# A change to a kernel

A Trainium2 kernel in Tile. Each change is traced through the code before it is run; then its result is given, and at the end why.

## The inputs

From the reference program:

~~~python
D_MODEL = 1024
BATCH = 1
SEQ = 1024
DEPTH = 1
DEC_BATCH = 8
DEC_SEQ = 4
PAST_LEN = 4096
PAGE_SIZE = 128
ATTN_WIDTH = D_MODEL // 2
HEAD_DIM = 64
N_HEADS = ATTN_WIDTH // HEAD_DIM
N_KV_HEADS = 2
GROUP = N_HEADS // N_KV_HEADS
KV_WIDTH = N_KV_HEADS * HEAD_DIM
WINDOW = 128
POOL_WIDTH = D_MODEL - ATTN_WIDTH
POOL_WINDOWS = (2, 4, 8, 16)
N_POOL_GROUPS = len(POOL_WINDOWS)
POOL_GROUP_WIDTH = POOL_WIDTH // N_POOL_GROUPS
POOL_STATE = max(POOL_WINDOWS) - 1
IN_WIDTH = ATTN_WIDTH + 2 * KV_WIDTH + POOL_WIDTH
MIX_WIDTH = ATTN_WIDTH + POOL_WIDTH
D_FF = ((8 * D_MODEL + 3 * 256 - 1) // (3 * 256)) * 256
PLE_DIM = 256
EPS = 1e-6
kernel_name = "hymba_pool_swa_sink_decoder_step"
_drawn_inputs = setup_inputs
def setup_inputs(seed: int = 0) -> dict:
    key = jax.random.key(seed)
    ks = jax.random.split(key, 24)
    f32 = jnp.float32
    def nrm(k, shape, scale):
        return jax.random.normal(k, shape, f32) * scale
    def gain(k, shape):
        return 1.0 + 0.1 * jax.random.normal(k, shape, f32)
    return {
        "x_prompt": nrm(ks[0], (BATCH, SEQ, D_MODEL), 1.0),
        "x_sample": nrm(ks[1], (DEC_BATCH, DEC_SEQ, D_MODEL), 1.0),
        "p_prompt": nrm(ks[2], (DEPTH, BATCH, SEQ, PLE_DIM), 1.0),
        "p_sample": nrm(ks[3], (DEPTH, DEC_BATCH, DEC_SEQ, PLE_DIM), 1.0),
        "cache_k": nrm(ks[4], (DEPTH, DEC_BATCH, WINDOW, N_KV_HEADS, HEAD_DIM), 1.0),
        "cache_v": nrm(ks[5], (DEPTH, DEC_BATCH, WINDOW, N_KV_HEADS, HEAD_DIM), 1.0),
        "state_pool": nrm(ks[6], (DEPTH, DEC_BATCH, POOL_STATE, POOL_WIDTH), 1.0),
        "norm_mix_pre": gain(ks[7], (DEPTH, D_MODEL)),
        "norm_mix_post": gain(ks[8], (DEPTH, D_MODEL)),
        "norm_ffn_pre": gain(ks[9], (DEPTH, D_MODEL)),
        "norm_ffn_post": gain(ks[10], (DEPTH, D_MODEL)),
        "w_in": nrm(ks[11], (DEPTH, D_MODEL, IN_WIDTH), D_MODEL ** -0.5),
        "w_out": nrm(ks[12], (DEPTH, MIX_WIDTH, D_MODEL), MIX_WIDTH ** -0.5),
        "attn_sinks": nrm(ks[13], (DEPTH, N_HEADS), 0.5),
        "w_pool": nrm(ks[14], (DEPTH, N_POOL_GROUPS, POOL_GROUP_WIDTH, POOL_GROUP_WIDTH), POOL_GROUP_WIDTH ** -0.5),
        "pool_scale": gain(ks[15], (DEPTH, POOL_WIDTH)),
        "w_gate": nrm(ks[16], (DEPTH, D_MODEL, D_FF), D_MODEL ** -0.5),
        "w_up": nrm(ks[17], (DEPTH, D_MODEL, D_FF), D_MODEL ** -0.5),
        "w_down": nrm(ks[18], (DEPTH, D_FF, D_MODEL), D_FF ** -0.5),
        "w_ple": nrm(ks[19], (DEPTH, PLE_DIM, D_MODEL), PLE_DIM ** -0.5),
        "w_ple_gate": nrm(ks[20], (DEPTH, D_MODEL, D_MODEL), D_MODEL ** -0.5),
    }
def setup_inputs(seed=0):
    import zlib
    import numpy as np
    out = dict(_drawn_inputs(seed))
    spreads = {}
    factors = {'attn_sinks': 8.0}
    for name, (base, spread) in spreads.items():
        noise = np.random.default_rng([zlib.crc32(name.encode()), seed]).standard_normal(out[name].shape)
        drawn = base * np.exp(spread * noise) if base else spread * noise
        out[name] = __import__('jax').numpy.asarray(drawn.astype(out[name].dtype))
    for name, factor in factors.items():
        out[name] = (out[name] * factor).astype(out[name].dtype)
    return out
~~~

## The kernel

This version passes the check below. Parts that the changes do not touch are left out, as marked.

~~~python
from contextlib import ExitStack
import numpy as np
import concourse.bass as bass
import concourse.tile as tile
from concourse import mybir
from concourse._compat import with_exitstack
from concourse.masks import make_identity
F32 = mybir.dt.float32
F32R = mybir.dt.float32r
AF = mybir.ActivationFunctionType
ALU = mybir.AluOpType
AX = mybir.AxisListType
P = 128
D = 1024
KC = D // P
SEQ = 1024
NDEC, DSEQ = 8, 4
T = SEQ + NDEC * DSEQ
G = 3
N = T // G
NS = (N,) * G
OFF = tuple(N * g for g in range(G + 1))
NX = N
TB = 4
WIN = 128
NB = SEQ // WIN
PW = (2, 4, 8, 16)
PST = 15
FFC = 22
SLAB = 2
NSLAB = FFC // SLAB
AHEAD = 5
LOOK = 4
PLE = 256
EPS = 1e-6
NEG = -1.0e30
UPRE = 16
UEXT = PST + DSEQ
ULEN = UPRE + SEQ + NDEC * UEXT
W_PAIRS = 4
W_RAW = 3
WARM = 8
A_SLOTS = 27
@with_exitstack
def trunk_kernel(
    ctx: ExitStack,
    tc: tile.TileContext,
    x,
    p,
    w_in,
    w_out_a,
    w_out_b,
    w_pool,
    w_gu,
    w_dn,
    w_pg,
    w_ple,
# ... lines 58 to 65 left out
    cv,
    st,
    y_o,
    kp_o,
# ... lines 70 to 75 left out
):
    nc = tc.nc
    te, ve, se, ge = nc.tensor, nc.vector, nc.scalar, nc.gpsimd
    cpool = ctx.enter_context(tc.tile_pool(name="cpool", bufs=1))
    wpool = ctx.enter_context(tc.tile_pool(name="wpool", bufs=1))
    apool = ctx.enter_context(tc.tile_pool(name="apool", bufs=1))
    spool = ctx.enter_context(tc.tile_pool(name="spool", bufs=2))
    psum = ctx.enter_context(tc.tile_pool(name="psum", bufs=8, space=bass.MemoryType.PSUM))
    dpool = ctx.enter_context(tc.tile_pool(name="dpool", bufs=1, space=bass.MemoryType.DRAM))
    cnt = [0]
    def nm(s):
        cnt[0] += 1
        return f"{s}{cnt[0]}"
    def act_tile(shape, dt=F32, s="a"):
        return apool.tile(shape, dt, tag="a", bufs=A_SLOTS, name=nm(s))
    def half(g, dt=F32, s="h"):
        return act_tile([P, 4, NS[g]], dt, s)
    pinned = [False]
    def mt(out, src):
        ins = te.transpose(out, src, ident)
        if pinned[0]:
            tc.keep_in_program_order(ins)
    def mm(*args, **kw):
        ins = te.matmul(*args, **kw)
        if pinned[0]:
            tc.keep_in_program_order(ins)
    def bank():
        return psum.tile([P, 512], F32, tag="b", name=nm("b"))
    def tmp(n, s="t", dt=F32):
        return spool.tile([P, n], dt, tag="tmp", bufs=6, name=nm(s), padded_shape=[P, NX])
    def const(shape, src=None, s="c", dt=F32):
        t = cpool.tile(shape, dt, name=nm(s))
        if src is not None:
            nc.scalar.dma_start(t, src)
        return t
    gn = const([P, 4, KC], gains)
    psc, skp, skd = const([P, 4]), const([P, 8]), const([P, 2])
    ident = const([P, P])
    make_identity(nc, ident)
    ones = const([P, P])
    ge.memset(ones, 1.0)
    ones_r = const([P, P], dt=F32R)
    ge.tensor_copy(ones_r, ones)
    epst = const([P, 1])
    ge.memset(epst, EPS)
    plan = []
    fixed = [False]
    def fix(ins):
        if fixed[0]:
            tc.keep_in_program_order(ins)
    def split(hi, lo, src):
        fix(se.copy(hi, src))
        fix(ve.tensor_tensor(lo, src, hi.bitcast(F32), op=ALU.subtract))
    raws, pairs = {}, {}
    def w_load(j):
        if j >= len(plan) or j in raws:
            return
        src, shape = plan[j]
        t = wpool.tile(shape, F32, tag="wr", bufs=W_RAW, name=nm("wr"))
        nc.sync.dma_start(t, src)
        raws[j] = t
    def w_tile(shape, s):
        return wpool.tile(shape, F32R, tag="wp", bufs=2 * W_PAIRS, name=nm(s))
    def w_split(j, home=None):
        if j >= len(plan) or j in pairs:
            return
        w_load(j)
        shape = plan[j][1]
        hi, lo = (home(shape, F32R) if home else w_tile(shape, s) for s in ("wh", "wl"))
        split(hi, lo, raws[j])
        pairs[j] = (hi, lo)
    def weights(j, ahead=W_PAIRS - 1):
        for i in range(j, j + ahead + 1):
            w_split(i)
            w_load(i + 1)
        return pairs[j]
    def add_plan(src, shape):
        plan.append((src, shape))
        return len(plan) - 1
    U0 = [add_plan(w_in[6 + c], [P, KC, P]) for c in range(4)]
    WK = add_plan(w_in[0], [P, KC, P])
    WV = add_plan(w_in[1], [P, KC, P])
    WQ = [add_plan(w_in[2 + c], [P, KC, P]) for c in range(4)]
    WOP = [add_plan(w_out_a[1, j], [P, 4, 256]) for j in range(2)]
    WOA, WO = [], []
    for _ in range(2):
        WOA.append([add_plan(w_out_a[0, j], [P, 4, 256]) for j in range(2)])
        WO.append([None] * 4 + [add_plan(w_out_b[m], [P, KC, P]) for m in range(4)])
    WALK = [(s, (2,)) for s in range(AHEAD)]
    WALK += [(s, (0, 1, 2)) for s in range(AHEAD, NSLAB)]
    WALK += [(s, (0, 1)) for s in range(AHEAD)]
    ITEMS = []
    def item(kind, *js):
        ITEMS.append((kind, js))
        return len(ITEMS) - 1
    def direct_item(src, shape):
        return item("direct", add_plan(src, shape))
    WGU, WD = [], []
    for s, gs in WALK:
        pairs_of = []
        for i in range(SLAB):
            c = SLAB * s + i
            jg = direct_item(w_gu[c, 0], [P, KC, P])
            if 0 not in gs:
                ju = direct_item(w_gu[c, 1], [P, KC, P])
            if i == 0 and WD:
                last_s = WALK[len(WD) - 1][0]
                WD[-1] = [direct_item(w_dn[last_s, j], [P, SLAB, 512]) for j in range(2)]
            if 0 in gs:
                ju = direct_item(w_gu[c, 1], [P, KC, P])
            js = item("sums", ITEMS[jg][1][0], ITEMS[ju][1][0]) if 0 in gs else None
            pairs_of.append((jg, ju, js))
        WGU.append(pairs_of)
        WD.append(None)
    WPE = [[], []]
    def plan_ple(n, m):
        wp = direct_item(w_ple[m // 4], [P, 2, 512]) if m % 4 == 0 else WPE[n][-1][0]
        WPE[n].append((wp, direct_item(w_pg[m], [P, KC, P])))
    FIRST = 1
    for m in range(FIRST):
        plan_ple(0, m)
    WD[-1] = [direct_item(w_dn[WALK[-1][0], j], [P, SLAB, 512]) for j in range(2)]
    for m in range(FIRST, KC):
        plan_ple(0, m)
    PAIRS = ((1, 0), (3, 2), (5, 4), (7, 6))
    W1 = {a: WPE[0][a] if a == KC - 1 else None for a, _ in PAIRS}
    wp1 = WPE[0][-1][0]
    wp0 = None
    for a in (5, 3, 1):
        if a == 3:
            wp0 = item("home", add_plan(w_ple[0], [P, 2, 512]))
        W1[a] = (wp0 if a < 4 else wp1), direct_item(w_pg[a], [P, KC, P])
    W2 = {}
    for a, b in PAIRS:
        ja = ITEMS[W1[a][1]][1][0] if a == 1 else add_plan(w_pg[a], [P, KC, P])
        jb = add_plan(w_pg[b], [P, KC, P])
        if a == 5:
            wp0 = item("home", add_plan(w_ple[1], [P, 2, 512]))
        W2[a] = wp0, item("half", jb), item("sums", ja, jb)
    made = {}
    def need(k, ahead=LOOK):
        for i in range(len(made), min(k + ahead + 1, len(ITEMS))):
            kind, js = ITEMS[i]
            if kind in ("direct", "home"):
                w_split(js[0], act_tile if kind == "home" else None)
                made[i] = pairs[js[0]]
            elif kind == "half":
                w_load(js[0])
                t = w_tile([P, KC, P], "w2")
                made[i] = t[:, 0:4, :], t[:, 4:8, :]
                split(*made[i], raws[js[0]][:, 4:8, :])
            else:
                for j in js:
                    w_load(j)
                made[i] = w_sums(*(raws[j] for j in js))
            for kind, js in ITEMS[i + 1 : i + 3]:
                for j in js:
                    w_load(j)
        return made[k]
    def gemm(ps, ops, start=True, stop=True):
        last = len(ops) - 1
        for i, (wh, wl, xh, xl) in enumerate(ops):
            mm(ps, wh, xh, start=start and i == 0, stop=False)
            mm(ps, wh, xl, start=False, stop=False)
            mm(ps, wl, xh, start=False, stop=stop and i == last)
    def ops8(w, xs):
        wh, wl = w
        return [
            (wh[:, k, :], wl[:, k, :], xs[k // 4][0][:, k % 4, :], xs[k // 4][1][:, k % 4, :])
            for k in range(KC)
        ]
    def rstd_steps(acc):
        n = acc.shape[1]
        w = n // TB
        sm = bank()
        for i in range(TB):
            mm(sm[:w, i : i + 1], acc[:, i * w : (i + 1) * w], ones[:, 0:1], start=True, stop=True)
        sd = spool.tile([P, TB], F32, tag="sd", name=nm("sd"))
        se.activation(sd[:w], sm[:w, :TB], AF.Sqrt, bias=epst[:w], scale=1.0 / D)
        ve.reciprocal(sd[:w], sd[:w])
        hl = spool.tile([P, 2, TB], F32R, tag="hl", name=nm("hl"))
        ve.tensor_copy(hl[:w, 0], sd[:w])
        ve.tensor_tensor(hl[:w, 1], sd[:w], hl[:w, 0].bitcast(F32), op=ALU.subtract)
        dgs = []
        for h in range(2):
            dg = tmp(n, "dg", F32R)
            ve.tensor_tensor(
                dg[:w].rearrange("p (i k) -> p i k", k=w),
                ident[:w, :w].unsqueeze(1).to_broadcast([w, TB, w]),
                hl[:w, h].bitcast(F32).unsqueeze(2).to_broadcast([w, TB, w]),
                op=ALU.mult,
            )
            dgs.append(dg)
        yield 6, 14
        ps = bank()
        for h in range(2):
            mm(ps[:, :n], ones_r[:w, :], dgs[h][:w], start=h == 0, stop=h == 1)
        return ps[:, :n]
    def acc_tile(g):
        return spool.tile([P, NS[g]], F32, tag=f"acc{g}", bufs=1, name=nm("acc"))
    def sum_halves(sqs, g):
        a, b = sqs
        ve.tensor_tensor(a, a, b, op=ALU.add)
        ve.tensor_tensor(a[:, 0:2, :], a[:, 0:2, :], a[:, 2:4, :], op=ALU.add)
        acc = acc_tile(g)
        ve.tensor_tensor(acc, a[:, 0, :], a[:, 1, :], op=ALU.add)
        return acc
    def bc4(r):
        return r.unsqueeze(1).to_broadcast([P, 4, r.shape[1]])
    def load(dst, src):
        tc.keep_in_program_order(nc.sync.dma_start(dst, src))
    tc.keep_in_program_order(se.activation(const([P, 1]), epst, AF.Sqrt))
    warm = bank()
    for _ in range(WARM):
        te.matmul(warm[:, :P], ones, ones, start=True, stop=True)
    xr = {}
    def x_load(g, h, n=1):
        xr[g, h] = half(g, s="xr")
        for c in range(0, 4, 4 // n):
            cs = slice(c, c + 4 // n)
            k = slice(4 * h + c, 4 * h + c + 4 // n)
            load(xr[g, h][:, cs, :], x[:, k, OFF[g] : OFF[g + 1]])
# ... lines 298 to 310 left out
    def x_squares(g):
        sqs = [xr[g, h] for h in range(2)]
        for t in sqs:
            fix(se.activation(t, t, AF.Square))
        acc1[g] = sum_halves(sqs, g)
    def u_load(c, h):
        j = U0[c]
        if h == 0:
            shape = plan[j][1]
            raws[j] = act_tile(shape) if c == 3 else wpool.tile(shape, F32, tag="wr", bufs=W_RAW, name=nm("wr"))
        load(raws[j][:, 4 * h : 4 * h + 4, :], plan[j][0][:, 4 * h : 4 * h + 4, :])
    def u_split(c, h):
        j = U0[c]
        if h == 0:
            pairs[j] = w_tile(plan[j][1], "wh"), w_tile(plan[j][1], "wl")
        split(*(t[:, 4 * h : 4 * h + 4, :] for t in pairs[j]), raws[j][:, 4 * h : 4 * h + 4, :])
# ... lines 327 to 353 left out
    for dst, src in ((psc, pscale), (skp, sink_p), (skd, sink_d)):
        load(dst, src)
    wpl = wpool.tile([P, 4, P], F32, tag="wr", bufs=W_RAW, name="wpl")
    nc.sync.dma_start(wpl, w_pool)
    mixp, mixa = [None] * G, [None] * G
    def mix_tiles(g):
        return half(g, F32R, "mh"), half(g, F32R, "ml")
# ... lines 361 to 369 left out
    def toks(a, g):
        lo, hi = UPRE + OFF[g], UPRE + min(SEQ, OFF[g + 1])
        parts = [(a[:, lo:hi], slice(0, hi - lo))]
        if hi - lo < NS[g]:
            d = a[:, UPRE + SEQ : ULEN].rearrange("p (b t) -> p b t", t=UEXT)
            parts.append((d[:, :, PST:], slice(hi - lo, NS[g])))
        return parts
    def like(a, v):
        return a.rearrange("p (b t) -> p b t", t=DSEQ) if len(v.shape) == 3 else a
# ... lines 379 to 383 left out
    def u_decode(c):
        return us[c][:, UPRE + SEQ : ULEN].rearrange("p (b t) -> p b t", t=UEXT)
    def u_prod(c, g, h):
        if h == 0:
            ups[c, g] = bank()
        ps = ups[c, g][:, : NS[g]]
        wh, wl = pairs[U0[c]]
        xh, xl = xs[g][h]
        for k in range(4):
            mm(ps, wh[:, 4 * h + k, :], xh[:, k, :], start=h == 0 and k == 0, stop=False)
            mm(ps, wh[:, 4 * h + k, :], xl[:, k, :], start=False, stop=False)
        for k in range(4):
            mm(ps, wl[:, 4 * h + k, :], xh[:, k, :], start=False, stop=h == 1 and k == 3)
    def u_evict(c, g):
        for v, cols in toks(us[c], g):
            ve.tensor_tensor(v, like(ups[c, g][:, cols], v), like(r1[g][:, cols], v), op=ALU.mult)
    def u_norm(steps, g):
        try:
            next(steps)
        except StopIteration as e:
            se.copy(acc1[g], e.value)
            r1[g] = acc1[g]
# ... lines 406 to 464 left out
    def u_mix(c):
        for g in range(G):
            ps = bank()
            hi, lo = mixp[g][0][:, c, :], mixp[g][1][:, c, :]
            gemm(ps[:, : NS[g]], [(wplh[:, c, :], wpll[:, c, :], hi, lo)])
            gc = psc[:, c : c + 1]
            se.activation(hi, ps[:, : NS[g]], AF.Identity, scale=gc)
            ve.scalar_tensor_tensor(lo, ps[:, : NS[g]], gc, hi.bitcast(F32), op0=ALU.mult, op1=ALU.subtract)
# ... lines 473 to 502 left out
        ps = bank()
# ... lines 504 to 507 left out
    ps = bank()
# ... lines 509 to 514 left out
        at = lo_tok
# ... lines 516 to 526 left out
    def softmax(t, nh, scale, sk, nsk):
        mx = spool.tile([P, nh], F32, tag="mx", name=nm("mx"))
        ve.tensor_reduce(mx, t, axis=AX.X, op=ALU.max)
        nmx = spool.tile([P, nh], F32, tag="nmx", name=nm("nmx"))
        ve.scalar_tensor_tensor(nmx, mx, -scale, nsk, op0=ALU.mult, op1=ALU.min)
        es = spool.tile([P, nh], F32, tag="es", name=nm("es"))
        ve.tensor_tensor(es, sk, nmx, op=ALU.add)
        se.activation(es, es, AF.Exp)
        sm = spool.tile([P, nh], F32, tag="sm", name=nm("sm"))
# ... lines 536 to 539 left out
        ve.tensor_tensor(sm, sm, es, op=ALU.add)
        ve.reciprocal(sm, sm)
        nk = t.shape[2]
        ge.tensor_tensor(t, t, sm.unsqueeze(2).to_broadcast([P, nh, nk]), op=ALU.mult)
    def m4(i):
        return am[:, i, :].unsqueeze(1).to_broadcast([P, 4, WIN])
    def v4(a):
        return a.rearrange("p (c k) -> p c k", k=WIN)
# ... lines 548 to 588 left out
        for n, (pt, at) in enumerate(parts):
# ... lines 590 to 604 left out
    NK = NDEC * WIN + NDEC * DSEQ
# ... lines 606 to 632 left out
    def dvalues(kv, pt, o):
        cols = slice(64 * kv, 64 * kv + 64)
        for b in range(NDEC):
            mm(o[cols, :P], cvt[:, b, cols], pt[:, b, :], start=b == 0, stop=False)
        mm(o[cols, :P], vdec[:, cols], pt[: NDEC * DSEQ, 8, :], start=False, stop=True)
    def out_pool(m, g):
        wh, wl = weights(WOP[m // 2], 1)
        cols = slice((m % 2) * P, (m % 2 + 1) * P)
        ps = bank()
        hi, lo = mixp[g]
        gemm(ps[:, : NS[g]], [(wh[:, k, cols], wl[:, k, cols], hi[:, k, :], lo[:, k, :]) for k in range(4)])
        se.copy(ys[g][0][:, m, :], ps[:, : NS[g]])
    acc = [acc_tile(g) for g in range(G)]
    def squares_into(acc_g, src, first):
        if first:
            se.activation(acc_g, src, AF.Square)
        else:
            sq = tmp(src.shape[-1], "sq")
            se.activation(sq, src, AF.Square)
            ve.tensor_tensor(acc_g, acc_g, sq, op=ALU.add)
    def out_attn(m, g):
        wh, wl = weights(WOA[g != 2][m // 2], 1)
        cols = slice((m % 2) * P, (m % 2 + 1) * P)
        ps = bank()
        hi, lo = mixa[g]
        gemm(ps[:, : NS[g]], [(wh[:, k, cols], wl[:, k, cols], hi[:, k, :], lo[:, k, :]) for k in range(4)])
        yv = ys[g][0][:, m, :]
        ve.tensor_tensor(yv, yv, ps[:, : NS[g]], op=ALU.add)
        squares_into(acc[g], yv, m == 0)
        se.activation(yv, yv, AF.Identity, scale=gn[:, 1, m : m + 1])
    def out_proj(m, g):
        w = weights(WO[g != 2][m], 0)
        ps = bank()
        if ys[g][1] is None:
            ys[g][1] = half(g, s="y")
        gemm(ps[:, : NS[g]], ops8(w, [mixa[g], mixp[g]]))
        se.activation(ys[g][1][:, m - 4, :], ps[:, : NS[g]], AF.Identity, scale=gn[:, 1, m : m + 1])
        squares_into(acc[g], ps[:, : NS[g]], False)
    fill = [(out_pool, m, g) for m in range(4) for g in (2, 0, 1)]
    fill += [(out_attn, m, 2) for m in range(4)] + [(out_proj, m, 2) for m in range(4, KC)]
    def filler(n):
        for _ in range(n):
            if fill:
                f, *at = fill.pop(0)
                f(*at)
# ... lines 678 to 709 left out
    x1d = [[dpool.tile([P, 4, NS[g]], F32, name=nm("x1d")) for _ in range(2)] for g in range(G)]
    fs = [None, None, []]
    now, dve = [0.0], [0.0]
    chains = []
    share = [0.6]
    def turn(n):
        now[0] += n
        for ch in [ch for ch in chains if ch[2]] or list(chains):
            while ch in chains and ch[1] <= now[0]:
                try:
                    load, wait = next(ch[0])
                except StopIteration:
                    chains.remove(ch)
                    break
                dve[0] = max(dve[0], now[0]) + load / share[0]
                ch[1] = dve[0] + wait
    def chain(steps, wait=0, alone=False):
        chains.append([steps, now[0] + wait, alone])
    def finish(ch_list):
        for ch in ch_list:
            for _ in ch[0]:
                pass
            chains.remove(ch)
    def ffn_steps(g):
        r = yield from rstd_steps(acc[g])
        for yh, xh in zip(ys[g], x1[g]):
            ve.tensor_tensor(yh, yh, bc4(r), op=ALU.mult)
            ve.tensor_tensor(xh, xh, yh, op=ALU.add)
            se.activation(yh, xh, AF.Square)
            yield 20, 0
        yield 0, 13
        acc2 = sum_halves(ys[g], g)
        yield 20, 6
        r = yield from rstd_steps(acc2)
        for h in range(2):
            nc.sync.dma_start(x1d[g][h], x1[g][h])
            for c in range(4):
                k = 4 * h + c
                ve.scalar_tensor_tensor(
                    ys[g][h][:, c, :], x1[g][h][:, c, :], gn[:, 2, k : k + 1], r, op0=ALU.mult, op1=ALU.mult
                )
            yield 14, 0
            if (g, h) == (1, 0):
                t_sum("T1")
                yield 20, 0
            else:
                op = f_operand(ys[g][h], g)
                yield 10, 0
                if g == 2:
                    fs[2].append(op)
                else:
                    f7[f"B{h + 1}{g + 1}"] = op
        if g == 1:
            for name in ("T3", "T2", "T4"):
                t_sum(name)
                yield 20, 0
    def f_operand(src, g):
        hi, lo = half(g, F32R, "fh"), half(g, F32R, "fl")
        split(hi, lo, src)
        return hi, lo
    f7 = {}
    def t_sum(name):
        (b11, b21), (b12, b22) = ys[0], ys[1]
        out, a, b = {
            "T1": (b11, b12, b11),
            "T3": (b12, b22, b12),
            "T2": (b22, b22, b11),
            "T4": (b21, b21, b22),
        }[name]
        ve.tensor_tensor(out, a, b, op=ALU.subtract)
        f7[name] = f_operand(out, 0)
    pinned[0] = True
    chain(ffn_steps(2), 8, alone=True)
    for m in range(4):
        for g in (0, 1):
            out_attn(m, g)
            turn(12)
    for m in range(4, KC):
        weights(WO[1][m], 0)
    for m in range(4, KC):
        out_proj(m, 0)
        turn(24)
    chain(ffn_steps(0), 19)
    for m in range(4, KC):
        out_proj(m, 1)
        need(0, m - 4)
        turn(24)
    chain(ffn_steps(1), 19)
    finish(chains[:-2])
    share[0] = 0.45
    hid = [None] * G
    new_hid = [None] * G
    def hid_put(g, slot, ht):
        split(new_hid[g][:, slot, :], new_hid[g][:, SLAB + slot, :], ht)
    def w_sums(a1, a2):
        a11, a12, a21, a22 = a1[:, 0:4, :], a1[:, 4:8, :], a2[:, 0:4, :], a2[:, 4:8, :]
        for out, a, b, op in (
            (a22, a21, a22, ALU.add),
            (a21, a11, a21, ALU.subtract),
            (a11, a22, a11, ALU.subtract),
            (a12, a12, a11, ALU.subtract),
        ):
            ge.tensor_tensor(out, a, b, op=op)
        two = []
        for src in (a1, a2):
            hl = w_tile([P, KC, P], "sh"), w_tile([P, KC, P], "sl")
            split(*hl, src)
            two.append(hl)
        (s24, s31) = two
        return {"S2": quarter(s24, 0), "S4": quarter(s24, 1), "S3": quarter(s31, 0), "S1": quarter(s31, 1)}
    def ops4(w, x):
        return [(w[0][:, k, :], w[1][:, k, :], x[0][:, k, :], x[1][:, k, :]) for k in range(4)]
    def quarter(w, h):
        return tuple(t[:, 4 * h : 4 * h + 4, :] for t in w)
    def gate_up(items, slot, gs, pending):
        ig, iu, is_ = items
        n = N
        def product(w, x):
            ps = bank()
            gemm(ps[:, :n], ops4(w, x))
            turn(12)
            return ps[:, :n]
        def direct(w):
            ps = bank()
            gemm(ps[:, :n], ops8(w, fs[2]))
            turn(24)
            return ps[:, :n]
        def add(out, a, ps):
            ve.tensor_tensor(out, a, ps, op=ALU.add)
        wg = need(ig)
        if 0 in gs:
            p1 = tmp(n, "p1")
            se.copy(p1, product(quarter(wg, 0), f7["B11"]))
        if 2 in gs:
            sl = tmp(n, "sl")
            se.activation(sl, direct(wg), AF.Silu)
        if 0 in gs:
            c11 = tmp(n, "c11")
            add(c11, p1, product(quarter(wg, 1), f7["B21"]))
            se.activation(c11, c11, AF.Silu)
        if pending and 0 in gs:
            pending()
        wu = need(iu)
        if 2 in gs:
            ve.tensor_tensor(sl, sl, direct(wu), op=ALU.mult)
        for g in gs:
            if slot == 0:
                new_hid[g] = half(g, F32R, "hid")
        if 2 in gs:
            hid_put(2, slot, sl)
        if pending and 0 not in gs:
            pending()
        if 0 not in gs:
            return
        if 2 not in gs:
            p4 = product(quarter(wu, 1), f7["T4"])
        s = need(is_)
        add(p1, p1, product(s["S2"], f7["T2"]))
        u3 = tmp(n, "u3")
        add(u3, p1, product(s["S3"], f7["T3"]))
        c21 = tmp(n, "c21")
        if 2 in gs:
            p4 = product(quarter(wu, 1), f7["T4"])
        add(c21, u3, p4)
        ve.tensor_tensor(c21, c21, c11, op=ALU.mult)
        hid_put(0, slot, c21)
        p5 = product(s["S1"], f7["T1"])
        add(u3, u3, p5)
        add(p1, p1, p5)
        add(p1, p1, product(s["S4"], f7["B22"]))
        se.activation(p1, p1, AF.Silu)
        ve.tensor_tensor(u3, u3, p1, op=ALU.mult)
        hid_put(1, slot, u3)
    os_ = [None] * G
    def down(n, m, g):
        wh, wl = need(WD[n][m // 4], 0 if n == len(WALK) - 1 else LOOK)
        cols = slice((m % 4) * P, (m % 4 + 1) * P)
        ps = bank()
        v = ps[:, : NS[g]]
        gemm(v, [(wh[:, k, cols], wl[:, k, cols], hid[g][:, k, :], hid[g][:, SLAB + k, :]) for k in range(SLAB)])
        turn(6)
        if os_[g] is None:
            os_[g] = [half(g, s="o") for h in range(2)]
        o = os_[g][m // 4][:, m % 4, :]
        if (g, m) not in begun:
            begun.add((g, m))
            se.copy(o, v)
        else:
            ve.tensor_tensor(o, o, v, op=ALU.add)
    begun = set()
    x2 = [[None] * 2 for _ in range(G)]
    x2s = [None] * G
    pls = [None] * G
    acc3 = [None] * G
    def last_down(n, m, g):
        down(n, m, g)
        if m == 0:
            acc3[g] = acc_tile(g)
        squares_into(acc3[g], os_[g][m // 4][:, m % 4, :], m == 0)
    e7 = {}
    def e_sum(name):
        (b11, b21), (b12, b22) = x2[0], x2[1]
        (t1, t3), (t2, t4) = os_[0], os_[1]
        out, a, b = {
            "T1": (t1, b12, b11),
            "T3": (t3, b22, b12),
            "T2": (t2, b22, t1),
            "T4": (t4, b21, t2),
        }[name]
        ve.tensor_tensor(out, a, b, op=ALU.subtract)
        e7[name] = f_operand(out, 0)
    def ple_steps(g):
        x2s[g] = []
        for h in range(2):
            x2[g][h] = half(g, s="x2")
            nc.sync.dma_start(x2[g][h], x1d[g][h])
        r = yield from rstd_steps(acc3[g])
        behind = tc.keep_in_program_order if g == 2 else lambda ins: ins
        for h in range(2):
            yh, xh = os_[g][h], x2[g][h]
            behind(ve.tensor_tensor(yh, yh, bc4(r), op=ALU.mult))
            for c in range(4):
                k = 4 * h + c
                behind(
                    ve.scalar_tensor_tensor(
                        xh[:, c, :], yh[:, c, :], gn[:, 3, k : k + 1], xh[:, c, :], op0=ALU.mult, op1=ALU.add
                    )
                )
                if g == 2 and c % 2:
                    yield 6, 0
            yield 12 if g == 2 else 24, 0
            if g == 2:
                x2s[g].append(f_operand(xh, g))
            elif (g, h) != (1, 0):
                e7[f"B{h + 1}{g + 1}"] = f_operand(xh, g)
            yield 10, 0
        pl = half(g, F32R, "pl")
        pls[g] = pl[:, 0:2, :], pl[:, 2:4, :]
        for k in range(2):
            pr = tmp(NS[g], "pr")
            nc.sync.dma_start(pr, p[:, k, OFF[g] : OFF[g + 1]])
            split(pl[:, k, :], pl[:, 2 + k, :], pr)
        yield 8, 0
        if g == 1:
            for name in ("T1", "T2", "T3", "T4"):
                e_sum(name)
                yield 20, 0
    END = len(WALK) - 1
    def downs(n):
        s, gs = WALK[n]
        hid[:] = old_hid
        for half_m in (range(4), range(4, KC)):
            for g in (2, 0, 1):
                for m in half_m:
                    if g in gs:
                        (last_down if g == 2 and s == NSLAB - 1 else down)(n, m, g)
        if s == NSLAB - 1:
            share[0] = 0.1
            chain(ple_steps(2), 19)
    for n, (s, gs) in enumerate(WALK):
        if n == AHEAD:
            finish(list(chains))
        old_hid = list(new_hid)
        for i in range(SLAB):
            gate_up(WGU[n][i], i, gs, (lambda: downs(n - 1)) if i == 0 and n else None)
    finish(list(chains))
    share[0] = 0.7
    def ple_end(gate, wp, m, g):
        ph, pl = pls[g]
        wh, wl = need(wp)
        cols = slice((m % 4) * P, (m % 4 + 1) * P)
        pp = bank()
        gemm(pp[:, :N], [(wh[:, k, cols], wl[:, k, cols], ph[:, k, :], pl[:, k, :]) for k in range(2)])
        turn(6)
        sg = tmp(N, "sg")
        se.activation(sg, gate, AF.Sigmoid)
        xm = x2[g][m // 4][:, m % 4, :]
        ve.tensor_tensor(sg, sg, pp[:, :N], op=ALU.mult)
        yo = tmp(N, "yo")
        ve.tensor_tensor(yo, sg, xm, op=ALU.add)
        nc.sync.dma_start(y_o[:, m, OFF[g] : OFF[g + 1]], yo)
    def ple_out(m, g):
        wp, w = WPE[0][m]
        need(wp)
        pg = bank()
        gemm(pg[:, :N], ops8(need(w), x2s[g]))
        turn(24)
        ple_end(pg[:, :N], wp, m, g)
    def product(w, x):
        ps = bank()
        gemm(ps[:, :N], ops4(w, x))
        turn(12)
        return ps[:, :N]
    p1s = []
    def ple_first(a):
        wp, w = W1[a]
        need(wp)
        wg = need(w)
        if not p1s:
            p1s.append(half(0, s="p1"))
        p1 = p1s[0][:, a // 2, :]
        se.copy(p1, product(quarter(wg, 0), e7["B11"]))
        c11 = tmp(N, "c11")
        ve.tensor_tensor(c11, p1, product(quarter(wg, 1), e7["B21"]), op=ALU.add)
        ple_end(c11, wp, a, 0)
    def ple_rest(a, b):
        wp, w, js = W2[a]
        p1 = p1s[0][:, a // 2, :]
        def add(out, x, ps):
            ve.tensor_tensor(out, x, ps, op=ALU.add)
        need(wp)
        a22 = need(w)
        p4 = product(a22, e7["T4"])
        s = need(js)
        add(p1, p1, product(s["S2"], e7["T2"]))
        u3 = tmp(N, "u3")
        add(u3, p1, product(s["S3"], e7["T3"]))
        c21 = tmp(N, "c21")
        add(c21, u3, p4)
        ple_end(c21, wp, b, 0)
        p5 = product(s["S1"], e7["T1"])
        add(u3, u3, p5)
        add(p1, p1, p5)
        ple_end(u3, wp, b, 1)
        add(p1, p1, product(s["S4"], e7["B22"]))
        ple_end(p1, wp, a, 1)
    hid[:] = new_hid
    for m in range(FIRST):
        ple_out(m, 2)
    for m in range(KC):
        last_down(END, m, 0)
    chain(ple_steps(0), 24)
    for m in range(KC):
        last_down(END, m, 1)
    chain(ple_steps(1), 54)
    for m in range(FIRST, KC):
        ple_out(m, 2)
    finish(chains[:1])
    for a in (7, 5, 3, 1):
        ple_first(a)
    finish(list(chains))
    for a, b in PAIRS:
        ple_rest(a, b)
_OUTS = [
    ("y", (P, KC, T)),
    ("kp", (P, WIN)),
    ("vp", (P, P)),
# ... lines 1057 to 1062 left out
def _layout(i):
    f = lambda a: np.asarray(a, dtype=np.float32) if not isinstance(a, np.ndarray) else a
    i = {k: f(v) for k, v in i.items()}
    tok = lambda a, s, c: np.concatenate([a.reshape(-1, c), s.reshape(-1, c)]).reshape(T, c // P, P).transpose(2, 1, 0)
    heads = np.concatenate([np.r_[64 * c : 64 * c + 64, 64 * (4 + c) : 64 * (4 + c) + 64] for c in range(4)])
    w_in = i["w_in"][0]
    w_in = w_in[:, np.r_[512:768, heads, 768:1280]]
    w_out = i["w_out"][0][np.r_[heads, 512:1024]]
    tiles = lambda w: w.reshape(w.shape[0] // P, P, w.shape[1] // P, P).transpose(2, 1, 0, 3)
    wd = i["w_down"][0]
    gains = np.stack([i[n][0].reshape(KC, P).T for n in ("norm_mix_pre", "norm_mix_post", "norm_ffn_pre", "norm_ffn_post")], 1)
    sinks = i["attn_sinks"][0]
    q, c = np.arange(WIN)[:, None], np.arange(WIN)[None, :]
    masks = np.stack([1.0 * (c <= q), np.where(c <= q, 0.0, NEG), 1.0 * (q <= c), 1.0 * (q > c)], 1)
    r = np.arange(P)[:, None]
    rb, rj = (r % 32) // DSEQ, r % DSEQ
    kb, kw = np.arange(NDEC * WIN)[None, :] // WIN, np.arange(NDEC * WIN)[None, :] % WIN
    nb, nj = np.arange(NDEC * DSEQ)[None, :] // DSEQ, np.arange(NDEC * DSEQ)[None, :] % DSEQ
    dmask = np.concatenate([(rb == kb) & (kw > rj), (rb == nb) & (nj <= rj)], 1)
    pfix = np.stack([np.maximum(w / (np.arange(16) + 1.0), 1.0) for w in PW])
    out = {
        "x": tok(i["x_prompt"], i["x_sample"], D),
        "p": tok(i["p_prompt"], i["p_sample"], PLE),
        "w_in": tiles(w_in),
        "w_out_a": w_out[:, :512].reshape(2, 4, P, 2, 256).transpose(0, 3, 2, 1, 4),
        "w_out_b": tiles(w_out[:, 512:]),
        "w_pool": i["w_pool"][0].transpose(1, 0, 2),
        "w_gu": np.stack([tiles(i["w_gate"][0]), tiles(i["w_up"][0])], 1),
        "w_dn": wd.reshape(NSLAB, SLAB, P, 2, 512).transpose(0, 3, 2, 1, 4),
        "w_pg": tiles(i["w_ple_gate"][0]),
        "w_ple": i["w_ple"][0].reshape(2, P, 2, 512).transpose(2, 1, 0, 3),
        "gains": gains,
        "pscale": i["pool_scale"][0].reshape(4, P).T,
        "sink_p": np.broadcast_to(sinks, (P, 8)),
        "sink_d": np.repeat(sinks.reshape(2, 4).T, 32, axis=0),
        "masks": masks.astype(np.float32),
        "dmask": np.where(dmask, 0.0, NEG).astype(np.float32),
        "pfix": np.broadcast_to(pfix, (P, 4, 16)).astype(np.float32),
        "ck": i["cache_k"][0].reshape(NDEC, WIN, P).transpose(2, 0, 1),
        "cv": i["cache_v"][0].reshape(NDEC, WIN, P).transpose(1, 0, 2),
        "st": i["state_pool"][0].reshape(NDEC, PST, 4, P).transpose(3, 2, 0, 1),
    }
    return {k: np.ascontiguousarray(v) for k, v in out.items()}
def kernel(**inputs):
    import concourse.bacc as _bacc
    from concourse.bass_utils import run_bass_kernel_spmd as _run
    nc = _bacc.Bacc("TRN2", target_bir_lowering=False, num_devices=1)
    arrays, args = {}, []
    for name, a in _layout(inputs).items():
        arrays[f"in_{name}_dram"] = a
        args.append(nc.dram_tensor(f"in_{name}_dram", a.shape, mybir.dt.from_np(a.dtype), kind="ExternalInput").ap())
    for name, shape in _OUTS:
        args.append(nc.dram_tensor(f"out_{name}_dram", shape, F32, kind="ExternalOutput").ap())
    with tile.TileContext(nc) as tc:
        trunk_kernel(tc, *args)
    r = _run(nc, [arrays], core_ids=[0])
    o = {name: np.asarray(r.results[0][f"out_{name}_dram"]) for name, _ in _OUTS}
    y = o["y"].transpose(2, 1, 0).reshape(T, D)
    kv = lambda a: a.reshape(1, -1, WIN, 2, 64)
    return (
        y[:SEQ].reshape(1, SEQ, D),
        y[SEQ:].reshape(NDEC, DSEQ, D),
        kv(o["kp"].T),
        kv(o["vp"]),
        o["pp"].transpose(2, 1, 0).reshape(1, 1, PST, 512),
        kv(o["ks"].transpose(1, 2, 0)),
        kv(np.concatenate([o["vs"].transpose(1, 0, 2), o["vn"].reshape(NDEC, DSEQ, P)], 1)),
        o["ps"].transpose(2, 3, 1, 0).reshape(1, NDEC, PST, 512),
    )
~~~

## The check

Each version is built for the chip and then run in the instruction-level simulator with its race detector on. The run must end, and the outputs must be finite and agree with the reference within bounds. A version can fail by a data race, a semaphore race, a deadlock, NaN or inf, wrong values, a read of memory that it has not written, or a refusal by the build. The simulator fills memory that was never written with NaN and refuses most reads of bytes that still belong to an earlier tile. Tile gives a tile its slot at its first write; tiles of one tag take their slots in the order in which the code first writes them, while other ready work may be reordered; a deadlock over slots is found when the kernel is built. The race detector takes semaphore waits and drains, with what follows from them, as order. Queue order serves between TensorE's matmuls and transposes, except in the row-tile case below; on another engine it does not order a compute instruction's write after an earlier compute instruction's read, whatever the distance. It also counts as data races, when nothing orders them, two engines on one PSUM bank and 32-partition quadrant, reads included; two matmuls from different row tiles of one tiling mode into one bank and quadrant; and two Pool instructions in which different Q7 cores both read or both write the same 16 partitions, the cores being counted from each operand's start partition. A wait on an engine's compute instruction covers its earlier compute instructions. Most reads of SBUF or PSUM bytes last written under another tensor's name are refused, padding included.

## Change 1, to the kernel above

~~~diff
--- before.py
+++ after.py
@@ -40,7 +40,7 @@
 W_PAIRS = 4
 W_RAW = 3
 WARM = 8
-A_SLOTS = 27
+A_SLOTS = 29
 @with_exitstack
 def trunk_kernel(
     ctx: ExitStack,
@@ -102,7 +102,9 @@
     def bank():
         return psum.tile([P, 512], F32, tag="b", name=nm("b"))
     def tmp(n, s="t", dt=F32):
-        return spool.tile([P, n], dt, tag="tmp", bufs=6, name=nm(s), padded_shape=[P, NX])
+        return spool.tile([P, n], dt, tag="tmp", bufs=5, name=nm(s), padded_shape=[P, NX])
+    def kept(s):
+        return spool.tile([P, N], F32, tag="hk", bufs=4, name=nm(s))
     def const(shape, src=None, s="c", dt=F32):
         t = cpool.tile(shape, dt, name=nm(s))
         if src is not None:
@@ -178,7 +180,7 @@
             jg = direct_item(w_gu[c, 0], [P, KC, P])
             if 0 not in gs:
                 ju = direct_item(w_gu[c, 1], [P, KC, P])
-            if i == 0 and WD:
+            if i == 0 and WD and 2 in WALK[len(WD) - 1][1]:
                 last_s = WALK[len(WD) - 1][0]
                 WD[-1] = [direct_item(w_dn[last_s, j], [P, SLAB, 512]) for j in range(2)]
             if 0 in gs:
@@ -187,15 +189,23 @@
             pairs_of.append((jg, ju, js))
         WGU.append(pairs_of)
         WD.append(None)
+    ORDER = list(range(AHEAD, NSLAB)) + list(range(AHEAD))
+    SETS = [ORDER[i : i + 2] for i in range(0, NSLAB, 2)]
+    QUARTER = {"P1": "11", "P2": "12", "P4": "22"}
+    FIVE, TWO = ("P1", "P2", "P4", "S2", "S3"), ("S1", "S4")
+    OPERAND = {"P1": "B11", "P2": "B21", "P4": "T4", "S2": "T2", "S3": "T3", "S1": "T1", "S4": "B22"}
+    STEPS = [(k, (0, 1)) for k in FIVE + TWO]
+    STEPS += [(k, at) for at in ((2, 3), (4, 5)) for k in FIVE]
+    STEPS += [(k, (2, 3, 4, 5)) for k in TWO]
+    WDN = {}
+    for k, at in STEPS:
+        for e in at:
+            WDN[k, e] = item("quarter" if k in QUARTER else "dsum", k, e)
     WPE = [[], []]
     def plan_ple(n, m):
         wp = direct_item(w_ple[m // 4], [P, 2, 512]) if m % 4 == 0 else WPE[n][-1][0]
         WPE[n].append((wp, direct_item(w_pg[m], [P, KC, P])))
-    FIRST = 1
-    for m in range(FIRST):
-        plan_ple(0, m)
-    WD[-1] = [direct_item(w_dn[WALK[-1][0], j], [P, SLAB, 512]) for j in range(2)]
-    for m in range(FIRST, KC):
+    for m in range(KC):
         plan_ple(0, m)
     PAIRS = ((1, 0), (3, 2), (5, 4), (7, 6))
     W1 = {a: WPE[0][a] if a == KC - 1 else None for a, _ in PAIRS}
@@ -213,6 +223,34 @@
             wp0 = item("home", add_plan(w_ple[1], [P, 2, 512]))
         W2[a] = wp0, item("half", jb), item("sums", ja, jb)
     made = {}
+    quarters = {}
+    def q_load(q, e):
+        if (q, e) not in quarters:
+            n = len(SETS[e])
+            if q == "11" and e < 4:
+                t = wpool.tile([P, n, 512], F32, tag="wr", bufs=W_RAW, name=nm("wq"))
+            else:
+                t = act_tile([P, n, 512], s="wq")
+            s0 = SETS[e][0]
+            row, col = int(q[1]) - 1, int(q[0]) - 1
+            nc.sync.dma_start(t, w_dn[s0 : s0 + n, col, :, row, :].rearrange("s p n -> p s n"))
+            quarters[q, e] = t
+        return quarters[q, e]
+    def q_loads(kind, js):
+        for q in (QUARTER[js[0]],) if kind == "quarter" else {"S2": ("21",)}.get(js[0], ()):
+            q_load(q, js[1])
+    def q_split(t):
+        hl = w_tile(t.shape, "qh"), w_tile(t.shape, "ql")
+        split(*hl, t)
+        return hl
+    def q_sum(k, e):
+        out, a, b, op = {
+            "S2": ("22", "21", "22", ALU.add),
+            "S3": ("21", "11", "21", ALU.subtract),
+            "S1": ("11", "22", "11", ALU.subtract),
+            "S4": ("12", "12", "11", ALU.subtract),
+        }[k]
+        ge.tensor_tensor(q_load(out, e), q_load(a, e), q_load(b, e), op=op)
     def need(k, ahead=LOOK):
         for i in range(len(made), min(k + ahead + 1, len(ITEMS))):
             kind, js = ITEMS[i]
@@ -224,13 +262,25 @@
                 t = w_tile([P, KC, P], "w2")
                 made[i] = t[:, 0:4, :], t[:, 4:8, :]
                 split(*made[i], raws[js[0]][:, 4:8, :])
+            elif kind == "quarter":
+                made[i] = q_split(q_load(QUARTER[js[0]], js[1]))
+                if js[0] == "P4":
+                    for n in ("S2", "S3", "S1", "S4"):
+                        q_sum(n, js[1])
+            elif kind == "dsum":
+                out = {"S2": "22", "S3": "21", "S1": "11", "S4": "12"}[js[0]]
+                made[i] = q_split(q_load(out, js[1]))
             else:
                 for j in js:
                     w_load(j)
                 made[i] = w_sums(*(raws[j] for j in js))
             for kind, js in ITEMS[i + 1 : i + 3]:
-                for j in js:
-                    w_load(j)
+                if kind not in ("quarter", "dsum"):
+                    for j in js:
+                        w_load(j)
+            for kind, js in ITEMS[i + 1 : i + 7]:
+                if kind in ("quarter", "dsum"):
+                    q_loads(kind, js)
         return made[k]
     def gemm(ps, ops, start=True, stop=True):
         last = len(ops) - 1
@@ -797,10 +847,41 @@
     chain(ffn_steps(1), 19)
     finish(chains[:-2])
     share[0] = 0.45
-    hid = [None] * G
-    new_hid = [None] * G
-    def hid_put(g, slot, ht):
-        split(new_hid[g][:, slot, :], new_hid[g][:, SLAB + slot, :], ht)
+    hid, new_hid = [None], [None]
+    staged = {}
+    spilled = {}
+    def hid_put(slot, ht):
+        split(new_hid[0][:, slot, :], new_hid[0][:, SLAB + slot, :], ht)
+    def stage(key, pair, src):
+        e = next(i for i, ps in enumerate(SETS) if pair in ps)
+        i = SETS[e].index(pair)
+        if (key, e) not in staged:
+            staged[key, e] = act_tile([P, 2, 2, N], F32R, "st")
+        t = staged[key, e]
+        split(t[:, i, 0, :], t[:, i, 1, :], src)
+        if i == len(SETS[e]) - 1:
+            d = dpool.tile([P, 2, 2, N], F32, name=nm("xd"))
+            nc.sync.dma_start(d[:, : i + 1], t[:, : i + 1].bitcast(F32))
+            spilled[key, e] = d
+    evens = []
+    def pair_put(pair, slot, h0, h1):
+        def sub(out, a, b):
+            ge.tensor_tensor(out, a, b, op=ALU.subtract)
+        if slot == 0:
+            stage("B11", pair, h0)
+            sub(h0, h1, h0)
+            stage("T1", pair, h0)
+            evens[:] = h0, h1
+            return
+        t1, b12 = evens
+        stage("B21", pair, h0)
+        stage("B22", pair, h1)
+        sub(t1, h1, t1)
+        stage("T2", pair, t1)
+        sub(h0, t1, h0)
+        stage("T4", pair, h0)
+        sub(b12, h1, b12)
+        stage("T3", pair, b12)
     def w_sums(a1, a2):
         a11, a12, a21, a22 = a1[:, 0:4, :], a1[:, 4:8, :], a2[:, 0:4, :], a2[:, 4:8, :]
         for out, a, b, op in (
@@ -821,7 +902,7 @@
         return [(w[0][:, k, :], w[1][:, k, :], x[0][:, k, :], x[1][:, k, :]) for k in range(4)]
     def quarter(w, h):
         return tuple(t[:, 4 * h : 4 * h + 4, :] for t in w)
-    def gate_up(items, slot, gs, pending):
+    def gate_up(items, pair, slot, gs, pending):
         ig, iu, is_ = items
         n = N
         def product(w, x):
@@ -852,11 +933,10 @@
         wu = need(iu)
         if 2 in gs:
             ve.tensor_tensor(sl, sl, direct(wu), op=ALU.mult)
-        for g in gs:
+        if 2 in gs:
             if slot == 0:
-                new_hid[g] = half(g, F32R, "hid")
-        if 2 in gs:
-            hid_put(2, slot, sl)
+                new_hid[0] = half(2, F32R, "hid")
+            hid_put(slot, sl)
         if pending and 0 not in gs:
             pending()
         if 0 not in gs:
@@ -865,34 +945,34 @@
             p4 = product(quarter(wu, 1), f7["T4"])
         s = need(is_)
         add(p1, p1, product(s["S2"], f7["T2"]))
-        u3 = tmp(n, "u3")
+        u3 = kept("u3")
         add(u3, p1, product(s["S3"], f7["T3"]))
-        c21 = tmp(n, "c21")
+        c21 = kept("c21")
         if 2 in gs:
             p4 = product(quarter(wu, 1), f7["T4"])
         add(c21, u3, p4)
         ve.tensor_tensor(c21, c21, c11, op=ALU.mult)
-        hid_put(0, slot, c21)
         p5 = product(s["S1"], f7["T1"])
         add(u3, u3, p5)
         add(p1, p1, p5)
         add(p1, p1, product(s["S4"], f7["B22"]))
         se.activation(p1, p1, AF.Silu)
         ve.tensor_tensor(u3, u3, p1, op=ALU.mult)
-        hid_put(1, slot, u3)
+        pair_put(pair, slot, c21, u3)
     os_ = [None] * G
-    def down(n, m, g):
-        wh, wl = need(WD[n][m // 4], 0 if n == len(WALK) - 1 else LOOK)
+    def down(n, m):
+        wh, wl = need(WD[n][m // 4])
         cols = slice((m % 4) * P, (m % 4 + 1) * P)
         ps = bank()
-        v = ps[:, : NS[g]]
-        gemm(v, [(wh[:, k, cols], wl[:, k, cols], hid[g][:, k, :], hid[g][:, SLAB + k, :]) for k in range(SLAB)])
+        v = ps[:, : NS[2]]
+        h = hid[0]
+        gemm(v, [(wh[:, k, cols], wl[:, k, cols], h[:, k, :], h[:, SLAB + k, :]) for k in range(SLAB)])
         turn(6)
-        if os_[g] is None:
-            os_[g] = [half(g, s="o") for h in range(2)]
-        o = os_[g][m // 4][:, m % 4, :]
-        if (g, m) not in begun:
-            begun.add((g, m))
+        if os_[2] is None:
+            os_[2] = [half(2, s="o") for h in range(2)]
+        o = os_[2][m // 4][:, m % 4, :]
+        if m not in begun:
+            begun.add(m)
             se.copy(o, v)
         else:
             ve.tensor_tensor(o, o, v, op=ALU.add)
@@ -901,11 +981,80 @@
     x2s = [None] * G
     pls = [None] * G
     acc3 = [None] * G
-    def last_down(n, m, g):
-        down(n, m, g)
-        if m == 0:
+    def finished(m, g):
+        first = acc3[g] is None
+        if first:
             acc3[g] = acc_tile(g)
-        squares_into(acc3[g], os_[g][m // 4][:, m % 4, :], m == 0)
+        o = os_[g][m // 4][:, m % 4, :]
+        squares_into(acc3[g], o, first)
+        se.activation(o, o, AF.Identity, scale=gn[:, 3, m : m + 1])
+    sums7 = {}
+    xops = {}
+    def x_get(n):
+        if n < len(STEPS):
+            k, at = STEPS[n]
+            for e in at:
+                key = OPERAND[k]
+                if (key, e) not in xops:
+                    w = len(SETS[e])
+                    t = act_tile([P, 2, 2, N], F32R, "xo")
+                    nc.sync.dma_start(t[:, :w].bitcast(F32), spilled[key, e][:, :w])
+                    xops[key, e] = t
+    def down7(n):
+        k, at = STEPS[n]
+        final = n >= len(STEPS) - len(FIVE + TWO)
+        for i in range(n, n + 3):
+            x_get(i)
+        if k not in sums7:
+            sums7[k] = half(0, s="u")
+            if len(sums7) == len(FIVE + TWO):
+                os_[0] = [sums7["P2"], sums7["P4"]]
+                os_[1] = [sums7["P1"], sums7["S3"]]
+        banks = [bank() for _ in range(4)] if len(at) > 2 else [None] * 4
+        def part(j, e):
+            wh, wl = need(WDN[k, e], 2)
+            x = xops[OPERAND[k], e]
+            cols = slice(j * P, (j + 1) * P)
+            ops = [(wh[:, i, cols], wl[:, i, cols], x[:, i, 0, :], x[:, i, 1, :]) for i in range(len(SETS[e]))]
+            gemm(banks[j][:, :N], ops, e == at[0], e == at[-1])
+            turn(3 * len(ops))
+        if len(at) > 2:
+            for e in at[:-1]:
+                for j in range(4):
+                    part(j, e)
+        for j in range(4):
+            if len(at) > 2:
+                part(j, at[-1])
+            else:
+                banks[j] = bank()
+                for e in at:
+                    part(j, e)
+            v = banks[j][:, :N]
+            u = {q: t[:, j, :] for q, t in sums7.items()}
+            def add(out, a, b):
+                ve.tensor_tensor(out, a, b, op=ALU.add)
+            if n < len(FIVE + TWO):
+                se.copy(u[k], v)
+                continue
+            add(u[k], u[k], v)
+            if not final:
+                continue
+            if k == "P2":
+                add(u["P2"], u["P1"], u["P2"])
+                finished(j, 0)
+            elif k == "S2":
+                add(u["P1"], u["P1"], u["S2"])
+            elif k == "S3":
+                add(u["S3"], u["S3"], u["P1"])
+                add(u["P4"], u["P4"], u["S3"])
+                finished(4 + j, 0)
+            elif k == "S1":
+                add(u["S3"], u["S3"], u["S1"])
+                add(u["P1"], u["P1"], u["S1"])
+                finished(4 + j, 1)
+            elif k == "S4":
+                add(u["P1"], u["P1"], u["S4"])
+                finished(j, 1)
     e7 = {}
     def e_sum(name):
         (b11, b21), (b12, b22) = x2[0], x2[1]
@@ -924,20 +1073,11 @@
             x2[g][h] = half(g, s="x2")
             nc.sync.dma_start(x2[g][h], x1d[g][h])
         r = yield from rstd_steps(acc3[g])
-        behind = tc.keep_in_program_order if g == 2 else lambda ins: ins
         for h in range(2):
             yh, xh = os_[g][h], x2[g][h]
-            behind(ve.tensor_tensor(yh, yh, bc4(r), op=ALU.mult))
-            for c in range(4):
-                k = 4 * h + c
-                behind(
-                    ve.scalar_tensor_tensor(
-                        xh[:, c, :], yh[:, c, :], gn[:, 3, k : k + 1], xh[:, c, :], op0=ALU.mult, op1=ALU.add
-                    )
-                )
-                if g == 2 and c % 2:
-                    yield 6, 0
-            yield 12 if g == 2 else 24, 0
+            ve.tensor_tensor(yh, yh, bc4(r), op=ALU.mult)
+            ve.tensor_tensor(xh, xh, yh, op=ALU.add)
+            yield 20, 0
             if g == 2:
                 x2s[g].append(f_operand(xh, g))
             elif (g, h) != (1, 0):
@@ -954,16 +1094,13 @@
             for name in ("T1", "T2", "T3", "T4"):
                 e_sum(name)
                 yield 20, 0
-    END = len(WALK) - 1
     def downs(n):
-        s, gs = WALK[n]
         hid[:] = old_hid
-        for half_m in (range(4), range(4, KC)):
-            for g in (2, 0, 1):
-                for m in half_m:
-                    if g in gs:
-                        (last_down if g == 2 and s == NSLAB - 1 else down)(n, m, g)
-        if s == NSLAB - 1:
+        for m in range(KC):
+            down(n, m)
+            if WALK[n][0] == NSLAB - 1:
+                finished(m, 2)
+        if WALK[n][0] == NSLAB - 1:
             share[0] = 0.1
             chain(ple_steps(2), 19)
     for n, (s, gs) in enumerate(WALK):
@@ -971,9 +1108,12 @@
             finish(list(chains))
         old_hid = list(new_hid)
         for i in range(SLAB):
-            gate_up(WGU[n][i], i, gs, (lambda: downs(n - 1)) if i == 0 and n else None)
+            first = i == 0 and n and 2 in WALK[n - 1][1]
+            gate_up(WGU[n][i], s, i, gs, (lambda: downs(n - 1)) if first else None)
+    share[0] = 0.3
+    for n in range(len(STEPS) - 2):
+        down7(n)
     finish(list(chains))
-    share[0] = 0.7
     def ple_end(gate, wp, m, g):
         ph, pl = pls[g]
         wh, wl = need(wp)
@@ -1033,18 +1173,14 @@
         ple_end(u3, wp, b, 1)
         add(p1, p1, product(s["S4"], e7["B22"]))
         ple_end(p1, wp, a, 1)
-    hid[:] = new_hid
-    for m in range(FIRST):
+    chain(ple_steps(0), 24)
+    down7(len(STEPS) - 2)
+    down7(len(STEPS) - 1)
+    share[0] = 0.7
+    chain(ple_steps(1), 24)
+    for m in range(KC):
         ple_out(m, 2)
-    for m in range(KC):
-        last_down(END, m, 0)
-    chain(ple_steps(0), 24)
-    for m in range(KC):
-        last_down(END, m, 1)
-    chain(ple_steps(1), 54)
-    for m in range(FIRST, KC):
-        ple_out(m, 2)
-    finish(chains[:1])
+    finish(chains[:-1])
     for a in (7, 5, 3, 1):
         ple_first(a)
     finish(list(chains))
@@ -1106,7 +1242,7 @@
 def kernel(**inputs):
     import concourse.bacc as _bacc
     from concourse.bass_utils import run_bass_kernel_spmd as _run
-    nc = _bacc.Bacc("TRN2", target_bir_lowering=False, num_devices=1)
+    nc = _bacc.Bacc("TRN2", target_bir_lowering=False, num_devices=1, dynamic_dma_scratch_size=1024)
     arrays, args = {}, []
     for name, a in _layout(inputs).items():
         arrays[f"in_{name}_dram"] = a
~~~

### Trace

1. Hunks in order.
- `A_SLOTS` goes from 27 to 29.
- Tag "tmp" drops from 6 to 5 slots, and a new tag "hk" has 4 slots of [P, 352] F32.
- `WD` items are planned only for walk entries that include group 2.
- New `ORDER`, `SETS`, `STEPS` and `WDN` add "quarter" and "dsum" items after the last gate/up item. The old last `WD` item goes.
- New `q_load`, `q_loads`, `q_split` and `q_sum`. Quarter "11" for `e < 4` goes to tag "wr" (`W_RAW = 3`), other quarters to tag "a".
- `need` gets the new kinds, and a six-item prefetch for quarters beside the two-item one for `w_load`.
- `hid` shrinks to one entry. `stage` and `pair_put` write operands in tag "a" and spill them to DRAM.
- `gate_up` takes `pair`, uses `kept`, and calls `pair_put`.
- `down` serves group 2 only. `finished`, `x_get` and `down7` are new.
- `ple_steps` drops the gain, which `finished` now applies. The tail order changes.
- `dynamic_dma_scratch_size=1024` is set.

2. Space, in bytes per partition. Printed tags after the change:
- a: 29·5632 = 163328
- wr: 3·4096 = 12288
- wp: 8·4096 = 32768
- tmp: 5·1408 = 7040
- hk: 4·1408 = 5632
- acc: 3·1408 = 4224

Together that is 225280. The Trainium skill's SBUF page gives 224 KiB active less the descriptor scratch, so 229376 − 1024, or about 228,200, which leaves about 2,900. Before the change: 152064 + 12288 + 32768 + 8448 + 4224 = 209792 against about 212,800, which leaves about 3,000. The printed constants and small spool tiles take about 2.2 KB in both. Room shrinks by 128 bytes, and tiles in omitted lines may use some of it. The total cannot be formed exactly. The smaller scratch harms nothing printed, since every printed DMA is issued from `nc.sync` or `nc.scalar`.

3. Indices of the quarters. `ORDER` is 5..10 then 0..4, so `SETS` is [5,6], [7,8], [9,10], [0,1], [2,3], [4]. Each set is consecutive, so `w_dn[s0 : s0 + n, col, :, row, :]` with shape [n, P, 512] rearranged to [P, n, 512] matches the tile. Set 5 has n = 1, and `stage` spills `: i + 1` = 1 entry, read back with `w = 1`. Shapes agree.

4. Legality of new operations. `pair_put` and `q_sum` subtract or add on GpSimd over SBUF tiles only. `down7` adds on VectorE with a single PSUM input. The banks of a four-set step hold four separate accumulation groups, one bank each, with `start` only at `at[0]`. These hold up.

5. Values of the seven products, group 0. P1+P2 gives the first half. P1+S2 plus S3 plus P4 gives the second. That is the same combination as `gate_up` uses. No suspicion stays on the algebra.

6. Tag "wr" has three slots. Question: does the six-item prefetch put a long-lived "11" quarter in front of a raw weight that must come first? The last walk entries are `(s, (0, 1))`, and the new condition `2 in WALK[len(WD) - 1][1]` is false for them, so no `WD` items lie between chunks. Call the last chunk's items L (gate), L+1 (up), L+2 (sums). The previous chunk is L−3, L−2, L−1. Then `WDN` starts: L+3 = (P1, 0), L+4 = (P1, 1), L+5 = (P2, 0).

7. Running `need` over these i by hand.
- i = L−4: the sums two chunks back. `ITEMS[i + 1 : i + 3]` covers L−3 and L−2, so raws gate' and up' of the previous chunk are loaded. The older pair is released by its `w_sums`.
- i = L−3: gate' is split. L−2 and L−1 are already loaded. `ITEMS[i + 1 : i + 7]` is L−2..L+3 and contains (P1, 0). `q_load("11", 0)` has `e < 4`, so it takes a "wr" tile. Live: gate', up', q11_0.
- i = L−2: up' is split. The two-item window is L−1 and L, so the last gate raw is loaded. The six-item window reaches L+4, so `q_load("11", 1)` makes another "wr" tile.
- i = L−1: `w_sums(gate', up')`, after which both can be released. The two-item window is L and L+1, so the last up raw is loaded. The six-item window reaches L+5, quarter "12", which is in tag "a".

The order of first writes in "wr" is therefore gate', up', q11_0, gateL, q11_1, upL.

8. Slots by that order. gate', up' and q11_0 fill the three. gateL takes gate' 's slot after its sums, and q11_1 takes up' 's. Live now: q11_0, gateL, q11_1. upL needs one of these three.

9. Who frees each of them?
- gateL: its last accessor is `w_sums(*(raws[j] for j in js))` at L+2. That call works in place on a1 and a2, e.g. `(a12, a12, a11, ALU.subtract)` and then `split(*hl, src)`. Its first operation on a1 reads and writes only a1 and a2 halves: a22 = a21 + a22, all in a2 = upL; a21 = a11 − a21, with a11 in a1 = gateL. It needs upL's data, so gateL waits on upL.
- q11_0: it is read by the P1 split, the sums S3, S1 and S4 in `q_sum`, and the S1 "dsum" split. A tile's release depends on all of its accessors.
- q11_1: the same, for e = 1.

10. Can q11_0 finish before upL is written? Its splits write "wp" tiles created in `q_split`, after the tiles "wh"/"wl" for upL at item L+1 and "sh"/"sl" at L+2. Tiles of one tag are first written in code order, and the "wp" tiles for upL need upL's data. So the P1 split of q11_0 cannot be scheduled before upL is loaded, and the S1 split even less. The cycle is closed: upL waits for a "wr" slot; the three holders wait for upL.

11. Could reordering help? Other ready work may be reordered, but within "wr" the first-write order stands, and q11_1 precedes upL. Every choice leads to the same three holders. A count check: `W_RAW = 3` is unchanged and `need` fills `made` strictly by index, so the `ahead` argument changes only when the code runs, not the order.

12. The remaining places, briefly. `x_get` and the "a" tag hold many live tiles (seven sums tiles, group 2's tiles, quarters, operands), which is a second slot risk. It lies later than the cycle above. Spilled tiles are written by `stage` before `x_get` reads them, through dependency-tracked DRAM tiles, and set 5's short DMA matches its read width. `finished` squares before applying the gain, which keeps the norm correct.

13. Weighing. The "wr" cycle at the last chunk of the walk follows from printed loops with definite indices and holds on every schedule. It is found when the kernel is built. The space total has 128 bytes less room and omitted tiles leave a small chance of a refusal first. Wrong values or races would come only after a build. The forecast is a deadlock over slots of tag "wr".

Verdict before the run: it deadlocks (chance of passing: 4 in 100).

### Result

The version deadlocked.

~~~text
DeadlockException: Deadlock detected!
Tile wr1309_8164 (needed by I-8165, InstDMACopy from kernel.py::137) is waiting for a slot of tag 'wr' of pool 'wpool' (bufs=3); all of that tag's slots are held by wq1288_8039, wq1300_8119, wr1299_8117.
If the tiles on a line above must be live at the same time, raise bufs= for their tag or give some of them another tag.
  line 1252, in kernel: with tile.TileContext(nc) as tc:
~~~

## Trying a fix

Steps 7 to 9 found it: wr1309_8164 is the last up raw, wq1288_8039 and wq1300_8119 the early "11" quarters, wr1299_8117 its gate, in bufs=3. The deadlock also hid wrong values: step 5 missed that `q_sum` exchanges S1 with S2 and `pair_put` negates T4.

~~~diff
--- before.py
+++ after.py
@@ -246,8 +246,8 @@
     def q_sum(k, e):
         out, a, b, op = {
-            "S2": ("22", "21", "22", ALU.add),
             "S3": ("21", "11", "21", ALU.subtract),
-            "S1": ("11", "22", "11", ALU.subtract),
-            "S4": ("12", "12", "11", ALU.subtract),
+            "S2": ("22", "22", "21", ALU.subtract),
+            "S1": ("11", "22", "11", ALU.add),
+            "S4": ("12", "12", "22", ALU.subtract),
         }[k]
         ge.tensor_tensor(q_load(out, e), q_load(a, e), q_load(b, e), op=op)
@@ -266,5 +266,5 @@
                 made[i] = q_split(q_load(QUARTER[js[0]], js[1]))
                 if js[0] == "P4":
-                    for n in ("S2", "S3", "S1", "S4"):
+                    for n in ("S3", "S2", "S1", "S4"):
                         q_sum(n, js[1])
             elif kind == "dsum":
@@ -279,6 +279,6 @@
                     for j in js:
                         w_load(j)
-            for kind, js in ITEMS[i + 1 : i + 7]:
-                if kind in ("quarter", "dsum"):
+            for d, (kind, js) in enumerate(ITEMS[i + 1 : i + 7]):
+                if kind in ("quarter", "dsum") and (d < 2 or js[0] != "P1" or js[1] > 3):
                     q_loads(kind, js)
         return made[k]
@@ -879,5 +879,5 @@
         sub(t1, h1, t1)
         stage("T2", pair, t1)
-        sub(h0, t1, h0)
+        sub(h0, h0, t1)
         stage("T4", pair, h0)
         sub(b12, h1, b12)
~~~

The "wr" order becomes last gate, last up, q11_0, q11_1, and the sums free a slot for q11_1. In place, S3 = 11 - 21, S2 = 22 - S3, S1 = S2 + 11 and S4 = 12 - S2 match `w_sums`, and T4 = B21 - T2 matches `t_sum`. Slots and lifetimes stay. Tag "a" reaches 29 but its waits appear to end in matmuls already supplied. The 128 bytes less room and omitted tiles remain the main risks. Chance of passing: 70 in 100.

The patched version passed the check.

The run confirms that the patched lines build and give right values; it was not run on a chip. The patch cures the fault and gives up the longer prefetch for the "11" quarters of the first four sets. "Slots and lifetimes stay" is false of those quarters: they now enter `wr` later. No run tested the hunks on `q_sum` and T4 alone, so their need rests on algebra.

## Why change 1 failed

By the rules given with the check, a slot is given at first write, in code order within a tag, so the tiles that come before another must not hold every slot of the tag while the release of each waits for that other. Before the change the printed main loop of `need` put only raw weights into `wr`, two items ahead, and each was released by its own split or by sums whose two inputs both fitted in the three slots.

On a chip. The build stops while the instructions are being ordered, so no program exists and nothing reaches a chip.

The trace in hindsight. The forecast was right, and steps 6 to 10 decided it. Step 2's sums recount to 225280 and 209792.

Step 5 ends with a false sentence: "No suspicion stays on the algebra". The final additions are those of `gate_up`, as it says, but the operands under the labels are not. In `w_sums`, S1 is a21 + a22 and S2 is that sum less a11; the failing `q_sum` puts the first under "S2" and the second under "S1". `sub(h0, t1, h0)` makes T4 = T2 − B21, while `t_sum` makes B21 − T2. By the algebra wrong values would have followed a successful build; no run showed them, since the patched version mends both places with the deadlock.

The failing build stopped on `wr`, so the doubt about space did not come first, and the patched version, with the same tags and slot counts, passed.

To carry over. When a longer prefetch window puts long-lived tiles into a small shared tag, list the first writes in code order and check that some holder can finish without the next tile. When a factored product is rebuilt elsewhere, compare every operand's label and sign, not only the final additions.
